# A change to a kernel

A Trainium2 kernel in raw Bass. Each change is traced through the code before it is run; then its result is given, and at the end why.

## The inputs

From the reference program:

~~~python
D_MODEL = 2048
BATCH = 1
SEQ = 256
DEPTH = 2
CTX_LEN = 256
GRID_W = 64
HEAD_DIM = 128
N_HEADS = (D_MODEL // 2) // HEAD_DIM
N_KV_HEADS = N_HEADS // 4
GQA_GROUP = N_HEADS // N_KV_HEADS
Q_WIDTH = N_HEADS * HEAD_DIM
KV_WIDTH = N_KV_HEADS * HEAD_DIM
N_FOURIER_GROUPS = 4
FOURIER_WIDTH = D_MODEL // 2
FOURIER_GROUP_DIM = FOURIER_WIDTH // N_FOURIER_GROUPS
EVEN_IN_WIDTH = FOURIER_WIDTH + Q_WIDTH + 2 * KV_WIDTH
EVEN_MIX_WIDTH = FOURIER_WIDTH + Q_WIDTH
WINDOW = 128
BLOCK = 128
ATTN_SCALE = HEAD_DIM ** -0.5
ROPE_THETA = 10000.0
ROPE_AXIS_DIM = HEAD_DIM // 2
CONV_WIDTH = 3
CONV_DIM = D_MODEL
D_FF = 4 * D_MODEL
N_MOD = 6
NORM_EPS = 1e-6
NEG_INF = -1e30
kernel_name = "hybrid_fourier_swa_shortconv_dit"
_drawn_inputs = setup_inputs
def setup_inputs(seed: int = 0) -> dict:
    key = jax.random.key(seed)
    ks = jax.random.split(key, 16)
    n_att = (DEPTH + 1) // 2
    n_conv = DEPTH // 2
    def nrm(k, shape, fan_in):
        return jax.random.normal(k, shape, jnp.float32) * fan_in ** -0.5
    return {
        "x": jax.random.normal(ks[0], (BATCH, SEQ, D_MODEL), jnp.float32),
        "c": jax.random.normal(ks[1], (BATCH, D_MODEL), jnp.float32),
        "ctx": jax.random.normal(ks[2], (BATCH, CTX_LEN, D_MODEL), jnp.float32),
        "c_ctx": jax.random.normal(ks[3], (D_MODEL,), jnp.float32),
        "w_mod": nrm(ks[4], (DEPTH, D_MODEL, N_MOD * D_MODEL), D_MODEL),
        "b_mod": 0.01 * jax.random.normal(ks[5], (DEPTH, N_MOD * D_MODEL), jnp.float32),
        "norm_gains": 1.0 + 0.01 * jax.random.normal(ks[6], (DEPTH, 4, D_MODEL), jnp.float32),
        "att_w_in": nrm(ks[7], (n_att, D_MODEL, EVEN_IN_WIDTH), D_MODEL),
        "att_sink": jax.random.normal(ks[8], (n_att, N_HEADS), jnp.float32),
        "att_w_out": nrm(ks[9], (n_att, EVEN_MIX_WIDTH, D_MODEL), EVEN_MIX_WIDTH),
        "conv_w_in": nrm(ks[10], (n_conv, D_MODEL, 3 * CONV_DIM), D_MODEL),
        "conv_w": nrm(ks[11], (n_conv, CONV_WIDTH, CONV_DIM), CONV_WIDTH),
        "conv_w_out": nrm(ks[12], (n_conv, CONV_DIM, D_MODEL), CONV_DIM),
        "mlp_w1": nrm(ks[13], (DEPTH, D_MODEL, D_FF), D_MODEL),
        "mlp_w2": nrm(ks[14], (DEPTH, D_FF, D_MODEL), D_FF),
    }
def setup_inputs(seed=0):
    import zlib
    import numpy as np
    out = dict(_drawn_inputs(seed))
    spreads = {}
    factors = {'b_mod': 2.704, 'norm_gains': 3.884, 'att_sink': 8.0}
    for name, (base, spread) in spreads.items():
        noise = np.random.default_rng([zlib.crc32(name.encode()), seed]).standard_normal(out[name].shape)
        drawn = base * np.exp(spread * noise) if base else spread * noise
        out[name] = __import__('jax').numpy.asarray(drawn.astype(out[name].dtype))
    for name, factor in factors.items():
        out[name] = (out[name] * factor).astype(out[name].dtype)
    return out
~~~

## The kernel

This version passes the check below. Parts that the changes do not touch are left out, as marked.

~~~python
from contextlib import ExitStack
import concourse.bass as bass
from concourse import mybir
F32 = mybir.dt.float32
F32R = mybir.dt.float32r
ALU = mybir.AluOpType
ACT = mybir.ActivationFunctionType
AX_X = mybir.AxisListType.X
RADD = bass.bass_isa.ReduceOp.add
P = 128
D = 2048
T = 256
KC = D // P
GW = 256
SLOTS = 4
CPS = KC // SLOTS
HEADS, KV_HEADS, HD = 8, 2, 128
GQA = HEADS // KV_HEADS
FOURIER = D // 2
# ... lines 20 to 24 left out
HALF = D // 2
UNIT = KC
W_START = 0
START_GROUPS = 16
PG_Q, PG_K, PG_V, PG_F = 0, 4, 6, 8
PG_WO = 12
PG_MLP = (20, 116)
PG_CONV = 84
PG_CO = 108
W_Q, W_K, W_V = 64, 80, 84
def slab_of(pg):
    return 4 * pg + 56
# ... lines 37 to 39 left out
U_MID, U_WO, U_MLP0, U_CONV, U_CO, U_MLP1 = 2, 4, 6, 14, 17, 18
HOOKS = ((), (), (), (0,), (1,), (2, 3))
BATCHES = ((0, 1), (1, 1), (2, 2), (4, 4), (8, 4), (12, 4))
def unit_col(u):
    l, v, h = UNITS[u]
    return l * 6 * KC + v * KC + h * (KC // 2)
def backbone_program(nc, x_in, c_in, ctx_in, c_ctx, w_mod, b_mod, gains, att_w_in, sink, att_w_out,
                     conv_w_in, conv_w, conv_w_out, mlp_w1, mlp_w2, tables, out):
    with ExitStack() as ctx:
        def sb(name, shape, dt=F32):
            return ctx.enter_context(nc.sbuf_tensor(name, shape, dt))
        def sem(name):
            return ctx.enter_context(nc.semaphore(name))
# ... lines 53 to 58 left out
        whi = sb("whi", [P, SLOTS, 1024], F32R)
        wlo = sb("wlo", [P, SLOTS, 1024], F32R)
# ... lines 61 to 69 left out
        vt = sb("vt", [P, 12 * KC])
# ... lines 71 to 78 left out
        ps = ctx.enter_context(nc.psum_tensor("ps", [P, 8, 512], F32))
# ... lines 80 to 99 left out
        cgc, cxv, cgb = fq[:, 8:10, :], fq[:, 10:12, :], fq[:, 12:14, :]
# ... lines 101 to 107 left out
        hi_ready, lo_ready, slab_used, m_used = (sem(n) for n in ("hi_ready", "lo_ready", "slab_used", "m_used"))
        b_copied, sum_done, y_part = (sem(n) for n in ("b_copied", "sum_done", "y_part"))
# ... lines 110 to 120 left out
        u_scaled, u_shifted, u_shifted_dve, u_hi, u_ready = (sem(n) for n in (
            "u_scaled", "u_shifted", "u_shifted_dve", "u_hi", "u_ready"))
# ... lines 123 to 130 left out
        relu2_ready, h_hi, h_ready = sem("relu2_ready"), sem("h_hi"), sem("h_ready")
# ... lines 132 to 143 left out
        def _(sp):
            def rows(t):
                return t.rearrange("(c p) -> c p", p=P)
            stage = acc[:, 0, :]
# ... lines 148 to 150 left out
            sp.dma_start(stage[:, 128:256], gains.rearrange("l g (c p) -> (l g c) p", p=P)).then_inc(small_landed, 16)
# ... lines 152 to 154 left out
            sp.dma_start(stage[0:48, 512:640], conv_w.rearrange("a k (c p) -> (a k c) p", p=P)).then_inc(small_landed, 16)
            sp.dma_start(sinkr[:, :], sink).then_inc(small_landed, 16)
            sp.dma_start(fq[:, :, :].rearrange("p c t -> p (c t)").rearrange("p (a d) -> p a d", a=2),
                         x_in[0].rearrange("(a p) d -> p a d", p=P)).then_inc(x_landed, 16)
            def load_slab(w, s, src):
                if not (isinstance(w, int) and w < SLOTS):
                    sp.wait_ge(lo_ready, w - (SLOTS - 1))
                sp.dma_start(raw[:, s, :].rearrange("p (c n) -> p c n", c=CPS), src).then_inc(w_landed[s], 16)
            def w_slab(wt, row0, col0, s):
                return wt[bass.ds(row0 + s * CPS * P, CPS * P), bass.ds(col0, GW)].rearrange("(c p) n -> p c n", p=P)
            def load_unit_slab(m, slot, l, k, col0):
# ... lines 166 to 192 stand in the diff
                    w = W_START + hv * KC + k
                    load_slab(w, w % SLOTS, w_mod[0, k * P:(k + 1) * P, col0:col0 + HALF].rearrange(
                        "p (c n) -> p c n", c=CPS))
                if hv == 0:
                    sp.dma_start(yf.rearrange("p (a d) -> p a d", a=2),
                                 ctx_in[0].rearrange("(a p) d -> p a d", p=P)).then_inc(ctx_landed, 16)
# ... lines 199 to 247 stand in the diff
                    sp.dma_start(out[0, a * P:(a + 1) * P, b * 512:(b + 1) * 512],
                                 ff[:, a * D + b * 512:a * D + (b + 1) * 512]).then_inc(out_stored, 16)
            sp.wait_ge(out_stored, 16 * 8)
        @block.tensor
        def _(pe):
            stage = acc[:, 0, :]
            pe.wait_ge(tab_landed, 16)
            pe.wait_ge(small_landed, 7 * 16)
            for n, col, dst in ((32, 0, 0), (128, 128, 32), (96, 256, 160), (96, 384, 256), (48, 512, 352)):
                last = pe.transpose(ps[:, 3, dst:dst + n], stage[0:n, col:col + 128], ident[0:n, 0:n])
            last.then_inc(small_t, 1)
            pe.matmul(ps[:, 2, 0:HEADS], ones[0:1, :], sinkr[:, :], start=True, stop=True).then_inc(sink_b, 1)
            def turn_input(src, landed, turned, copied, bank):
                pe.wait_ge(landed, 16)
                for i in range(8):
                    if i >= 2:
                        pe.wait_ge(copied, i - 1)
                    for c in range(2):
                        for a in range(2):
                            last = pe.transpose(ps[:, bank + i % 2, c * T + a * P:c * T + (a + 1) * P],
# ... lines 268 to 315 left out
            def group(pg, w0, src, banks, input_waits, src2=None, free=None):
                if not (isinstance(pg, int) and pg < 2):
                    pe.wait_ge(sum_done, pg - 1 if free is None else free)
                for s in range(SLOTS):
                    pe.wait_ge(lo_ready, w0 + (s + 1))
                    for sm_, n in input_waits(s):
                        pe.wait_ge(sm_, n)
                    for c in range(CPS):
                        k = s * CPS + c
                        for m in range(2):
                            for i, inp in enumerate((src,) if src2 is None else (src, src2)):
                                bk = banks[2 * i + m]
                                pe.matmul(ps[:, bk, :], whi[:, s, c * GW + m * P:c * GW + (m + 1) * P], inp[:, k, :],
                                          start=(k == 0), stop=False)
                                last = pe.matmul(ps[:, bk, 0:T], wlo[:, s, c * GW + m * P:c * GW + (m + 1) * P],
# ... lines 331 to 345 stand in the diff
            pe.wait_ge(sum_done, PG_WO)
            pe.wait_ge(rope_step, 4 * 5)
            def scores(un):
                hd, qt = divmod(un, 2)
# ... lines 350 to 353 left out
            def turn_probs(un):
# ... lines 355 to 357 left out
                for kt in range(4):
                    last = pe.transpose(ps[:, 4 + un % 2, kt * P:(kt + 1) * P], prob[un % 2][:, kt * P:(kt + 1) * P],
                                        ident)
                last.then_inc(pt_done, 1)
            def values(hd):
# ... lines 363 to 365 left out
                for kt in range(4):
                    last = pe.matmul(ps[:, 6, (hd % 2) * T:(hd % 2 + 1) * T],
# ... lines 368 to 406 left out
            def boundary_sums(j, n_sq):
                pe.wait_ge(ssq_done, 8 * (j + 1))
                for m in range(2):
                    last = pe.matmul(ps[:, 6, 0:T], ones, ssq[:, m, :], start=(m == 0), stop=(m == 1))
                last.then_inc(norm_sum, 1)
                if n_sq:
                    sums_of_squares(7, 8 + 4 * j)
            def mlp_groups(l):
# ... lines 415 to 438 stand in the diff
                          lambda s: [(conv_ready, 2 * (s + 1))])
            boundary_sums(2, 4)
            mlp_groups(1)
            boundary_sums(3, 0)
            for b in range(4):
                pe.wait_ge(x_step, 13 + b)
                for a in range(2):
# ... lines 446 to 448 left out
                    for c in range(4):
                        last = pe.transpose(ps[:, n % 4, c * P:(c + 1) * P], x[:, 4 * b + c, a * P:(a + 1) * P], ident)
                    last.then_inc(out_t, 1)
        @block.scalar
        def _(act):
            def hi(w, s):
                act.wait_ge(w_landed[s], w * 4 + (16 - 4 * s) if not isinstance(w, int) else 16 * (w // SLOTS + 1))
                if not (isinstance(w, int) and w < SLOTS):
                    act.wait_ge(slab_used, w - (SLOTS - 1))
                act.activation(whi[:, s, :], raw[:, s, :], ACT.Copy).then_inc(hi_ready, 1)
            def his(w0):
                for s in range(SLOTS):
                    hi(w0 + s, s)
# ... lines 462 to 517 left out
            def modulate(n0, xr, mt, gs, shift, hooks):
                for b, (c0, n) in enumerate(BATCHES):
# ... lines 520 to 523 left out
                    for c in range(mine):
                        last = act.activation(mt[b % 2][:, c, :], xr[b % 2][:, c, :], ACT.Identity,
                                              scale=gs[:, c0 + c], bias=shift[:, c0 + c])
# ... lines 527 to 535 left out
            def context_high(b):
                act.wait_ge(c_scaled, b + 1)
                for c in range(4 * b, 4 * b + 4):
                    last = act.activation(fq[:, c, :], fq[:, c, :], ACT.Identity, scale=modc_col(0, 1)[:, c],
                                          bias=modc_col(1, 1)[:, c])
                last.then_inc(c_shifted, 1)
                act.wait_ge(c_shifted, b + 1)
                act.activation(h[:, 4 * b:4 * b + 4, 0:T], fq[:, 4 * b:4 * b + 4, :], ACT.Copy).then_inc(c_hi, 1)
            def right_half(pg, bank, w_end):
                act.wait_ge(slab_used, w_end)
# ... lines 546 to 555 stand in the diff
            right_half(PG_K + 1, 4, W_K + 4)
# ... lines 557 to 577 stand in the diff
                act.wait_ge(negm_ready, un + 1)
                if un >= 2:
                    act.wait_ge(pt_done, un - 1)
                act.activation(sm[:, 2, un:un + 1], nsink[:, 0, hd:hd + 1], ACT.Exp, bias=sm[:, 1, un:un + 1])
                act.activation(prob[un % 2], ps[:, un % 3, :], ACT.Exp, bias=sm[:, 1, un:un + 1], scale=SCALE,
                               accum_out=sm[:, 3, un:un + 1]).then_inc(p_ready, 1)
            def probs_turned(un):
# ... lines 585 to 588 left out
                act.activation(probT[hd % 2][:, :, qt * P:(qt + 1) * P],
                               ps[:, 4 + un % 2, :].rearrange("p (k q) -> p k q", k=4), ACT.Copy).then_inc(pt_copied, 1)
# ... lines 591 to 618 left out
            def y_squares(pg, i):
                act.wait_ge(sum_done, pg + 1)
                act.activation(sq, y[:, bass.ds(i * 2, 2), :], ACT.Square).then_inc(ysq_ready, 1)
                act.wait_ge(ysq_ready, y_count(pg) + i + 1)
                for m in range(2):
                    c = bass.ds(i * 2 + m, 1)
                    last = act.activation(y[:, c, :], y[:, c, :], ACT.Copy, scale=der[:, 0, c])
                last.then_inc(yg_ready, 1)
# ... lines 627 to 637 stand in the diff
                act.wait_ge(sq_used, 12 + 4 * j)
# ... lines 639 to 645 stand in the diff
                    def f(pg, i):
                        act.wait_ge(relu2_ready, q * 8 + i + (32 * l + 1))
                        act.activation(h[:, bass.ds(i * 2, 2), 0:T], relu2, ACT.Copy).then_inc(h_hi, 1)
                    return f
                def quarter(q, after2, opened=False):
                    stage(pg0, 8, h_high(q), q, opened)
                    stage(pg0 + 8, 8, after2, q)
                quarter(0, lambda pg, i: None, opened=True)
# ... lines 654 to 663 stand in the diff
                pg0 += 48
                with act.Fori(0, 3) as b:
                    for j in range(2):
                        his(b * 8 + (w0 + 4 * j + 4))
                        right_half(b * 2 + (pg0 + j), 2 * j, b * 8 + (w0 + 4 * j + 4))
                        after(b * 2 + (pg0 + j), b * 2 + j)
                his(w0 + 28)
                right_half(pg0 + 6, 0, w0 + 28)
                after(pg0 + 6, 6)
# ... lines 673 to 687 stand in the diff
            triple(0, opened=True)
            with act.Fori(1, 8) as t:
# ... lines 690 to 699 stand in the diff
                act.activation(ff[:, a * D + b * 512:a * D + (b + 1) * 512], ps[:, n % 4, :], ACT.Copy).then_inc(out_copied, 1)
        @block.vector
        def _(dve):
            def lo(w, s):
                dve.wait_ge(hi_ready, w + 1)
                dve.tensor_tensor(wlo[:, s, :], raw[:, s, :], whi[:, s, :], ALU.subtract).then_inc(lo_ready, 1)
            def los(w0):
                for s in range(SLOTS):
                    lo(w0 + s, s)
# ... lines 709 to 720 left out
            def unit_slabs(m0, un, k0, js, parity):
                for j in js:
                    m_parity[0], unit_parity[0] = j % 2, parity
                    unit_slab(m0 + j, un, k0 + j)
            def finish_unit(un, col):
                dve.wait_ge(unit_masked, un + 1)
                if not (isinstance(un, int) and un == 0):
                    dve.wait_ge(mod_ready, un)
                dve.tensor_reduce(t8[:, :], red[:, :].rearrange("p (c f) -> p c f", f=P), AX_X,
                                  ALU.add).then_inc(unit_read, 1)
                dve.wait_ge(unit_read, un + 1)
                dve.tensor_tensor(vt[:, bass.ds(col, KC // 2)], t8[:, :], bT[:, bass.ds(col, KC // 2)],
                                  ALU.add).then_inc(mod_ready, 1)
# ... lines 734 to 805 left out
            def context_low(b):
                c = fq[:, 4 * b:4 * b + 4, :]
                dve.tensor_tensor(c, c, stat[:, 3, :].unsqueeze(1).broadcast_to([P, 4, T]), ALU.mult).then_inc(c_scaled, 1)
                dve.wait_ge(c_hi, b + 1)
                dve.tensor_tensor(h[:, 4 * b:4 * b + 4, T:2 * T], c, h[:, 4 * b:4 * b + 4, 0:T],
                                  ALU.subtract).then_inc(c_ready, 1)
            def add_halves(pg, bank, dst):
                dve.wait_ge(b_copied, pg + 1)
                dve.tensor_tensor(dst, ps[:, bank:bank + 2, 0:T], tmp[:, :, :], ALU.add).then_inc(sum_done, 1)
            def rope(pg, r, dst):
                dve.wait_ge(sum_done, pg + 1)
                for a, b in ((0, 32), (32, 0), (64, 96), (96, 64)):
                    last = dve.tensor_copy(qsw[a:a + 32], qs[b:b + 32])
                last.then_inc(rope_step, 1)
                dve.wait_ge(rope_step, r * 4 + 1)
                dve.tensor_tensor(qs, qs, cosT.unsqueeze(1).broadcast_to([P, 2, T]), ALU.mult).then_inc(rope_step, 1)
                dve.tensor_tensor(qsw, qsw, sinT.unsqueeze(1).broadcast_to([P, 2, T]), ALU.mult).then_inc(rope_step, 1)
# ... lines 823 to 842 stand in the diff
            add_halves(PG_K + 1, 4, kT[:, :, T:2 * T])
            att_group(5)
            add_halves(PG_V, 2, vsum[:, :, 0:T])
            add_halves(PG_V + 1, 6, vsum[:, :, T:2 * T])
# ... lines 847 to 870 stand in the diff
                dve.tensor_copy(v[:, :, kv * HD:(kv + 1) * HD],
                                ps[:, 4 + kv, :].rearrange("p (k d) -> p k d", k=4)).then_inc(v_ready, 1)
            def row_max(un):
                hd, qt = divmod(un, 2)
# ... lines 875 to 878 left out
                dve.tensor_reduce(sm[:, 0, un:un + 1], ps[:, un % 3, :], AX_X, ALU.max).then_inc(max_ready, 1)
# ... lines 880 to 882 left out
            def normalize(un):
                dve.wait_ge(p_ready, un + 1)
                col = slice(un, un + 1)
# ... lines 886 to 925 left out
            def take_y(j):
                def f(pg, bank, i):
                    add_halves(pg, bank, y[:, bass.ds(i * 2, 2), :])
                    add_squares(i + 8 * j, j)
                return f
            open_y(0, 2 * KC, KC)
            stage(PG_WO, 4, U_WO, 4, take_y(0), u_par=0)
            finish_unit(3, unit_col(3))
            def take_y_second(j):
                def f(pg, bank, i):
# ... lines 936 to 944 stand in the diff
                def scale_y(b):
                    dve.wait_ge(yg_ready, 8 * j + min(2 * b + 2, 8))
                    dve.tensor_tensor(chunks(y, b), chunks(y, b), stat[:, 1, :].unsqueeze(1).broadcast_to([P, 4, T]),
                                      ALU.mult).then_inc(y_scaled, 1)
                scale_y(0)
                for b in range(4):
                    if b < 3:
                        scale_y(b + 1)
                    dve.wait_ge(y_scaled, 4 * j + b + 1)
# ... lines 954 to 959 stand in the diff
                dve.scalar_tensor_tensor(out=der[:, 1, :], in0=vt[:, scale:scale + KC], scalar=1.0,
                                         in1=gT[:, gain:gain + KC], op0=ALU.add, op1=ALU.mult).then_inc(gs_ready, 1)
                dve.wait_ge(gs_ready, j + 1)
# ... lines 963 to 969 stand in the diff
                    def f(pg, bank, i):
                        n = q * 8 + i + 32 * l
                        add_halves(pg, bank, tsum)
                        dve.wait_ge(sum_done, pg + 1)
# ... lines 974 to 977 left out
                        dve.tensor_tensor(h[:, bass.ds(i * 2, 2), T:2 * T], relu2, h[:, bass.ds(i * 2, 2), 0:T],
                                          ALU.subtract).then_inc(h_ready, 1)
                        dve.wait_ge(h_ready, n + 1)
# ... lines 981 to 990 left out
                def quarter(q, un, n_m, col, take2, first=False):
                    stage(pg0, 8, un, n_m, take_h(q), q, 0, first)
                    if n_m and not first:
                        finish_unit(un - 1, col - 8)
                    stage(pg0 + 8, 8, un + 1, n_m, take2, q, 1)
                    if n_m:
                        finish_unit(un, col)
                quarter(0, u0, 2, unit_col(u0), lambda pg, bank, i: add_halves(pg, bank, y[:, bass.ds(i * 2, 2), :]),
                        first=True)
                with dve.Fori(0, 2) as q:
                    quarter(q + 1, q * 2 + (u0 + 2), loop_units, q * KC + unit_col(8), add_to_y(q + 1))
                def take_last(pg, bank, i):
# ... lines 1003 to 1005 left out
                if loop_units:
                    finish_unit(u0 + 5, unit_col(u0 + 5))
                else:
                    finish_unit(u0 + 1, unit_col(u0 + 1))
# ... lines 1010 to 1017 stand in the diff
                    for j in range(2):
                        los(b * 8 + (w1 + 4 * j + 4))
                        take_last(b * 2 + (pg1 + j), 2 * j, b * 2 + j)
# ... lines 1021 to 1030 stand in the diff
            def triple(t, t0, un, n_m, opened=False):
# ... lines 1032 to 1040 stand in the diff
                    if j == 1:
                        dve.wait_ge(sum_done, pg + 1)
                        dve.tensor_tensor(zpad[:, :, 1:T + 1], cgc, cxv, ALU.mult).then_inc(conv_step, 1)
                        dve.wait_ge(conv_step, step + 1)
                        for tap, wait in ((1, 2), (0, 3), (2, 4)):
                            for m in range(2):
                                z = zpad[:, m, tap:tap + T]
                                w_tap = cwT[:, bass.ds(t * 2 + (tap * KC + 2 * t0 + m), 1)]
                                if tap == 1:
                                    last = dve.tensor_scalar(cy[:, m, :], z, w_tap, None, ALU.mult)
                                else:
                                    last = dve.scalar_tensor_tensor(out=cy[:, m, :], in0=z, scalar=w_tap,
                                                                    in1=cy[:, m, :], op0=ALU.mult, op1=ALU.add)
                            last.then_inc(conv_step, 1)
                            dve.wait_ge(conv_step, step + wait)
                hc = bass.ds(t * 2 + 2 * t0, 2)
                dve.wait_ge(sum_done, pg + 1)
                dve.tensor_tensor(cv, cgb, cy, ALU.mult).then_inc(conv_step, 1)
                dve.wait_ge(conv_step, step + 5)
                dve.wait_ge(v_hi, t + (t0 + 1))
                dve.tensor_tensor(h[:, hc, T:2 * T], cv, h[:, hc, 0:T], ALU.subtract).then_inc(conv_ready, 1)
                dve.wait_ge(conv_ready, t + (t0 + 1))
            for t0, n_t, un, n_m in CONV_PARTS:
                if t0 == 0:
                    triple(0, 0, un, n_m, opened=True)
                with dve.Fori(1 if t0 == 0 else 0, n_t) as t:
# ... lines 1067 to 1077 stand in the diff
            pool.wait_ge(row_t, 4)
            for i in range(2):
                pool.memset(acc[:, i, :], 0.0).then_inc(acc_zeroed, 1)
            for un in range(len(UNITS)):
                pool.wait_ge(m_used, UNIT * (un + 1))
# ... lines 1083 to 1087 left out
                pool.tensor_tensor(r, r, ident.unsqueeze(1).broadcast_to([P, KC // 2, P]), ALU.mult).then_inc(unit_masked, 1)
# ... lines 1089 to 1092 left out
def conv_unit_slabs(i, n_m):
    return range(i * n_m // 12, (i + 1) * n_m // 12)
# ... lines 1095 to 1134 left out
~~~

## The check

Each version is built for the chip and then run in the instruction-level simulator with its race detector on. The run must end, and the outputs must be finite and agree with the reference within bounds. A version can fail by a data race, a semaphore race, a deadlock, NaN or inf, wrong values, a read of memory that it has not written, or a refusal by the build. The simulator fills memory that was never written with NaN and refuses most reads of bytes that still belong to an earlier tile.

## Change 1, to the kernel above

~~~diff
--- before.py
+++ after.py
@@ -166,27 +166,33 @@
                 if not (isinstance(m, int) and m < 2):
                     sp.wait_ge(m_used, m - 1)
                 sp.dma_start(mraw[:, slot, :], w_mod[l, bass.ds(k * P, P), bass.ds(col0, HALF)]).then_inc(m_landed[slot], 16)
-            def group_and_units(w0, wt, row0, col0, m0, k0, l, mcol, n_m):
+            def group_slabs(wt, row0, col0):
+                return lambda s: w_slab(wt, row0, col0, s)
+            def pair_slabs(wt, row0, col0, half):
+                return lambda i: w_slab(wt, row0, col0 + i % 2 * GW, 2 * half + i // 2)
+            def group_and_units(w0, source, m0, k0, l, mcol, n_m):
                 for s in range(SLOTS):
-                    if wt is not None:
-                        load_slab(w0 + s, s, w_slab(wt, row0, col0, s))
+                    if source is not None:
+                        load_slab(w0 + s, s, source(s))
                     for j in range(s * n_m // SLOTS, (s + 1) * n_m // SLOTS):
                         load_unit_slab(m0 + j, j % 2, l, k0 + j, mcol)
-            def stage_loads(w0, wt, row0, col0, n, m0, k_per_group, l, mcol, ahead):
+            def stage_loads(w0, wt, row0, col0, n, m0, k_per_group, l, mcol, ahead, opened=False):
                 km = k_per_group
-                def pair(b):
+                def pair(b, first=False):
                     for j in range(2):
-                        group_and_units(w0 + b * 8 + 4 * (j + 1), wt, row0, col0 + (b * 2 + (j + 1)) * GW,
+                        source = (pair_slabs(wt, row0, col0, 1) if first and j == 0
+                                  else group_slabs(wt, row0, col0 + (b * 2 + (j + 1)) * GW))
+                        group_and_units(w0 + b * 8 + 4 * (j + 1), source,
                                         m0 + b * (2 * km) + j * km, b * (2 * km) + j * km, l, mcol, km)
-                if n == 4:
-                    pair(0)
-                else:
-                    with sp.Fori(0, n // 2 - 1) as b:
+                if n == 4 or opened:
+                    pair(0, opened)
+                if n > 4:
+                    with sp.Fori(1 if opened else 0, n // 2 - 1) as b:
                         pair(b)
                 b = n // 2 - 1
-                group_and_units(w0 + (8 * b + 4), wt, row0, col0 + (2 * b + 1) * GW, m0 + 2 * b * km, 2 * b * km,
-                                l, mcol, km)
-                group_and_units(w0 + (8 * b + 8), *ahead, m0 + (2 * b + 1) * km, (2 * b + 1) * km, l, mcol, km)
+                group_and_units(w0 + (8 * b + 4), group_slabs(wt, row0, col0 + (2 * b + 1) * GW), m0 + 2 * b * km,
+                                2 * b * km, l, mcol, km)
+                group_and_units(w0 + (8 * b + 8), ahead, m0 + (2 * b + 1) * km, (2 * b + 1) * km, l, mcol, km)
             for hv in range(4):
                 col0 = (1 - hv // 2) * D + (hv % 2) * HALF
                 for k in range(KC):
@@ -199,49 +205,56 @@
             wi, wo = att_w_in[0], att_w_out[0]
             mcol = lambda un: UNITS[un][1] * D + UNITS[un][2] * HALF
             for s in range(SLOTS):
-                load_slab(W_Q + s, s, w_slab(wi, 0, 1024, s))
+                load_slab(W_Q + s, s, pair_slabs(wi, 0, FOURIER, 0)(s))
             sp.wait_ge(sq_used, 8)
             m = 0
             for i, (wt, col0) in enumerate([(wi, 1280), (wi, 1536), (wi, 1792), (wi, 2048), (wi, 2304), (wi, 0),
                                             (wi, 256), (wi, 512), (wi, 768), (wo, 0)]):
                 n_m = UNIT_SHARE[i]
-                group_and_units(W_Q + 4 * (i + 1), wt, 0, col0, m, m % UNIT, 0, mcol(m // UNIT), n_m)
+                source = pair_slabs(wi, 0, FOURIER, 1) if i == 0 else group_slabs(wt, 0, col0)
+                group_and_units(W_Q + 4 * (i + 1), source, m, m % UNIT, 0, mcol(m // UNIT), n_m)
                 m += n_m
             for un in (U_MID, U_MID + 1):
                 for k in range(KC):
                     load_unit_slab(UNIT * un + k, k % 2, 0, k, mcol(un))
-            stage_loads(slab_of(PG_WO), wo, 0, 0, 4, UNIT * U_WO, 4, 0, mcol(U_WO), (wo, 0, 4 * GW))
+            stage_loads(slab_of(PG_WO), wo, 0, 0, 4, UNIT * U_WO, 4, 0, mcol(U_WO),
+                        group_slabs(wo, 0, 4 * GW))
             stage_loads(slab_of(PG_WO + 4), wo, 0, 4 * GW, 4, UNIT * (U_WO + 1), 4, 0, mcol(U_WO + 1),
-                        (mlp_w1[0], 0, 0))
+                        pair_slabs(mlp_w1[0], 0, 0, 0))
             def mlp_loads(l, u0, loop_units, ahead):
                 w1, w2 = mlp_w1[l], mlp_w2[l]
                 w0 = slab_of(PG_MLP[l])
-                def quarter(q, un, n_m, ml, mc1, mc2, nxt):
-                    stage_loads(w0 + q * 64, w1, 0, q * D, 8, un * UNIT, n_m, ml, mc1, (w2, q * D, 0))
+                def quarter(q, un, n_m, ml, mc1, mc2, nxt, opened=False):
+                    stage_loads(w0 + q * 64, w1, 0, q * D, 8, un * UNIT, n_m, ml, mc1, group_slabs(w2, q * D, 0), opened)
                     stage_loads(w0 + q * 64 + 32, w2, q * D, 0, 8, un * UNIT + UNIT, n_m, ml, mc2, nxt)
-                quarter(0, u0, 2, l, 5 * D, 5 * D + HALF, (w1, 0, D))
+                quarter(0, u0, 2, l, 5 * D, 5 * D + HALF, group_slabs(w1, 0, D), opened=True)
                 with sp.Fori(0, 2) as q:
-                    quarter(q + 1, q * 2 + (u0 + 2), loop_units, 1, q * D, q * D + HALF, (w1, 0, (q + 2) * D))
+                    quarter(q + 1, q * 2 + (u0 + 2), loop_units, 1, q * D, q * D + HALF,
+                            group_slabs(w1, 0, (q + 2) * D))
                 quarter(3, u0 + 6, loop_units, 1, 2 * D, 2 * D + HALF, ahead)
-            mlp_loads(0, U_MLP0, 2, (conv_w_in[0], 0, D))
             ci = conv_w_in[0]
-            def triple_loads(t, t0, w0, m0, k0, l, col, n_m, nxt_w, nxt_col):
+            mlp_loads(0, U_MLP0, 2, lambda i: w_slab(ci, 0, (1 + i % 2) * D, i // 2))
+            def triple_loads(t, t0, w0, m0, k0, l, col, n_m, nxt_w, nxt_col, opened=False):
                 for j, (wt, col0) in enumerate(((ci, t * GW + (t0 * GW + 2 * D)), (ci, t * GW + t0 * GW),
                                                  (nxt_w, nxt_col))):
                     for s in range(SLOTS):
-                        load_slab(w0 + (4 * (j + 1) + s), s, w_slab(wt, 0, col0, s))
+                        source = (w_slab(ci, 0, (1 + s % 2) * D, 2 + s // 2) if opened and j == 0
+                                  else w_slab(wt, 0, col0, s))
+                        load_slab(w0 + (4 * (j + 1) + s), s, source)
                         for i in conv_unit_slabs(4 * j + s, n_m):
                             load_unit_slab(m0 + i, i % 2, l, k0 + i, col)
             w0 = slab_of(PG_CONV)
             for t0, n_t, un, n_m in CONV_PARTS:
                 whole = n_t if t0 + n_t < 8 else n_t - 1
-                with sp.Fori(1, whole + 1) as t:
+                if t0 == 0:
+                    triple_loads(0, 0, w0, UNIT * un, 0, 1, mcol(un), n_m, ci, D + GW, opened=True)
+                with sp.Fori(2 if t0 == 0 else 1, whole + 1) as t:
                     triple_loads(t, t0 - 1, t * 12 + (w0 + 12 * (t0 - 1)), t * n_m + (UNIT * un - n_m),
                                  t * n_m - n_m, 1, mcol(un), n_m, ci, t * GW + (D + t0 * GW))
             triple_loads(7, 0, w0 + 84, UNIT * un + 7 % n_t * n_m, 7 % n_t * n_m, 1, mcol(un), n_m, conv_w_out[0], 0)
             co = conv_w_out[0]
-            stage_loads(slab_of(PG_CO), co, 0, 0, 8, UNIT * U_CO, 2, 1, mcol(U_CO), (mlp_w1[1], 0, 0))
-            mlp_loads(1, U_MLP1, 0, (None, 0, 0))
+            stage_loads(slab_of(PG_CO), co, 0, 0, 8, UNIT * U_CO, 2, 1, mcol(U_CO), pair_slabs(mlp_w1[1], 0, 0, 0))
+            mlp_loads(1, U_MLP1, 0, None)
             for b in range(4):
                 for a in range(2):
                     sp.wait_ge(out_copied, 2 * b + a + 1)
@@ -331,15 +344,36 @@
                                                  inp[:, k, 0:T], start=False, stop=(k == KC - 1))
                         if c == CPS - 1:
                             last.then_inc(slab_used, 1)
-            u_waits = lambda base: (lambda s: [(u_ready, base + s + 3)])
+            def open_pair(pg0, w0, src, base):
+                first_batch = [0, 1, 2, 2]
+                for i in range(2):
+                    if pg0:
+                        pe.wait_ge(sum_done, pg0 - 1 + i)
+                for i in range(2 * SLOTS):
+                    s, g = divmod(i, 2)
+                    pe.wait_ge(lo_ready, w0 + i + 1)
+                    if g == 0 and s:
+                        pe.wait_ge(u_ready, base + s + 3)
+                    for c in range(CPS):
+                        k = s * CPS + c
+                        if i == 0 and (c == 0 or first_batch[c] > first_batch[c - 1]):
+                            pe.wait_ge(u_ready, base + first_batch[c] + 1)
+                        for m in range(2):
+                            cols = slice(c * GW + m * P, c * GW + (m + 1) * P)
+                            pe.matmul(ps[:, 2 * g + m, :], whi[:, i % SLOTS, cols], src[:, k, :],
+                                      start=(k == 0), stop=False)
+                            last = pe.matmul(ps[:, 2 * g + m, 0:T], wlo[:, i % SLOTS, cols], src[:, k, 0:T],
+                                             start=False, stop=(k == KC - 1))
+                    last.then_inc(slab_used, 1)
             def stage_groups(pg0, n, src, input_waits, w0=None):
                 with pe.Fori(0, n // 2) as b:
                     for j in range(2):
                         w = (slab_of(pg0) if w0 is None else w0) + 4 * j
                         pe_pg = b * 2 + (pg0 + j)
                         group(pe_pg, b * 8 + w, src, (2 * j, 2 * j + 1), input_waits)
-            for i in range(4):
-                group(PG_Q + i, W_Q + 4 * i, u, (2 * (i % 2), 2 * (i % 2) + 1), u_waits(0) if i == 0 else lambda s: [])
+            open_pair(PG_Q, W_Q, u, 0)
+            for i in range(2, 4):
+                group(PG_Q + i, W_Q + 4 * i, u, (2 * (i % 2), 2 * (i % 2) + 1), lambda s: [])
             group(PG_K, W_K, u, (0, 1, 4, 5), lambda s: [(c_ready, s + 1)], h)
             group(PG_V, W_V, u, (2, 3, 6, 7), lambda s: [], h, free=4)
             stage_groups(PG_F, 4, u, lambda s: [])
@@ -415,24 +449,30 @@
                 pg0 = PG_MLP[l]
                 u0 = (6, 18)[l]
                 h0 = 32 * l
-                def quarter(q):
+                def quarter(q, opened=False):
                     for part, src in ((0, u), (1, h)):
-                        waits = u_waits(u0) if part == 0 else (lambda s: [(h_ready, q * 8 + (h0 + 2 * (s + 1)))])
-                        with pe.Fori(0, 4) as b:
+                        waits = (lambda s: []) if part == 0 else (lambda s: [(h_ready, q * 8 + (h0 + 2 * (s + 1)))])
+                        first = opened and part == 0
+                        if first:
+                            open_pair(pg0, slab_of(pg0), u, u0)
+                        with pe.Fori(1 if first else 0, 4) as b:
                             for j in range(2):
                                 pg = q * 16 + b * 2 + (pg0 + 8 * part + j)
                                 group(pg, q * 64 + b * 8 + (slab_of(pg0) + 32 * part + 4 * j), src,
                                       (2 * j, 2 * j + 1), waits)
-                quarter(0)
+                quarter(0, opened=True)
                 with pe.Fori(0, 2) as q:
                     quarter(q + 1)
                 quarter(3)
             boundary_sums(0, 4)
             mlp_groups(0)
             boundary_sums(1, 4)
-            with pe.Fori(0, 8) as t:
+            open_pair(PG_CONV, slab_of(PG_CONV), u, 12)
+            group(PG_CONV + 2, slab_of(PG_CONV + 2), u, (4, 5), lambda s: [])
+            with pe.Fori(1, 8) as t:
                 for j in range(3):
-                    group(t * 3 + (PG_CONV + j), t * 12 + (slab_of(PG_CONV) + 4 * j), u, (2 * j, 2 * j + 1), u_waits(12))
+                    group(t * 3 + (PG_CONV + j), t * 12 + (slab_of(PG_CONV) + 4 * j), u, (2 * j, 2 * j + 1),
+                          lambda s: [])
             with pe.Fori(0, 4) as b:
                 for j in range(2):
                     group(b * 2 + (PG_CO + j), b * 8 + slab_of(PG_CO + j), h, (2 * j, 2 * j + 1),
@@ -546,10 +586,21 @@
                 if not (isinstance(pg, int) and pg == 0):
                     act.wait_ge(sum_done, pg)
                 act.activation(tmp[:, :, :], ps[:, bank:bank + 2, T:2 * T], ACT.Copy).then_inc(b_copied, 1)
-            for i in range(4):
-                if i:
-                    his(W_Q + 4 * i + 4)
-                context_high(i)
+            def open_halves(pg0, w0, after):
+                for s in range(SLOTS - 1):
+                    hi(w0 + 8 + s, s)
+                right_half(pg0, 0, w0 + 7)
+                after(0)
+                hi(w0 + 11, 3)
+                right_half(pg0 + 1, 2, w0 + 8)
+                after(1)
+            context_high(0)
+            open_halves(PG_Q, W_Q, lambda i: context_high(1) if i else None)
+            context_high(2)
+            for i in range(2, 4):
+                his(W_Q + 4 * i + 4)
+                if i == 2:
+                    context_high(3)
                 right_half(PG_Q + i, 2 * (i % 2), W_Q + 4 * i + 4)
             his(W_V)
             right_half(PG_K, 0, W_K + 4)
@@ -557,21 +608,23 @@
             his(slab_of(PG_F))
             right_half(PG_V, 2, W_V + 4)
             right_half(PG_V + 1, 6, W_V + 4)
-            def stage(pg0, n, after, q=None, opened=False):
+            def stage(pg0, n, after, q=None, opened=False, closing=False):
                 w0 = slab_of(pg0)
-                def pair(b, ready):
+                def pair(b, last=False):
                     for j in range(2):
                         pg, w = b * 2 + (pg0 + j), b * 8 + (w0 + 4 * j)
                         if q is not None:
                             pg, w = q * 16 + pg, q * 64 + w
-                        if not (ready and j == 0):
+                        if not (last and j == 1):
                             his(w + 4)
                         right_half(pg, 2 * j, w + 4)
                         after(pg, b * 2 + j)
                 if opened:
-                    pair(0, True)
-                with act.Fori(1 if opened else 0, n // 2) as b:
-                    pair(b, False)
+                    open_halves(pg0, w0, lambda i: after(pg0 + i, i))
+                with act.Fori(1 if opened else 0, n // 2 - closing) as b:
+                    pair(b)
+                if closing:
+                    pair(n // 2 - 1, last=True)
             stage(PG_F, 4, lambda pg, i: None)
             def probabilities(un):
                 hd = un // 2
@@ -627,11 +680,12 @@
             y_stage = [0]
             def y_count(pg):
                 return 8 * y_stage[0]
-            def boundary(j, shift, hooks):
+            def boundary(j, shift, w0=None):
                 act.wait_ge(norm_sum, j + 1)
                 root(stat[:, 0, :], 6)
                 if shift is None:
                     return
+                his(w0)
                 for b in range(4):
                     act.wait_ge(x_step, 4 * j + b + 1)
                     square(8 + 4 * j + b, xf[:, b * 1024:(b + 1) * 1024])
@@ -639,7 +693,7 @@
                 root(stat[:, 2, :], 7)
                 act.wait_ge(gs_ready, j + 1)
                 modulate(6 + 6 * j, late_xr, late_mt, der[:, 1, :].unsqueeze(2), vt[:, shift:shift + KC].unsqueeze(2),
-                         hooks)
+                         lambda s: hi(w0 + 4 + s, s))
             def mlp(l):
                 pg0 = PG_MLP[l]
                 def h_high(q):
@@ -654,10 +708,10 @@
                 with act.Fori(0, 2) as q:
                     quarter(q + 1, lambda pg, i: None)
                 y_stage[0] = 1 + 2 * l
+                stage(pg0, 8, h_high(3), 3)
                 if l == 0:
-                    quarter(3, y_squares)
+                    stage(pg0 + 8, 8, y_squares, 3, closing=True)
                 else:
-                    stage(pg0, 8, h_high(3), 3)
                     stage_end(pg0 + 8, y_squares)
             def stage_end(pg0, after):
                 w0 = slab_of(pg0) + 192
@@ -673,15 +727,16 @@
                 right_half(pg0 + 7, 2, w0 + 32)
                 after(pg0 + 7, 7)
             act.wait_ge(gg_ready, 1)
-            stage(PG_WO, 8, y_squares)
-            boundary(0, 3 * KC, lambda s: hi(slab_of(PG_MLP[0]) + 4 + s, s))
+            stage(PG_WO, 8, y_squares, closing=True)
+            boundary(0, 3 * KC, slab_of(PG_MLP[0]))
             mlp(0)
-            boundary(1, 6 * KC, lambda s: hi(slab_of(PG_CONV) + 4 + s, s))
+            boundary(1, 6 * KC, slab_of(PG_CONV))
             def triple(t, opened=False):
-                for j in range(3):
+                if opened:
+                    open_halves(PG_CONV, slab_of(PG_CONV), lambda i: None)
+                for j in range(2 if opened else 0, 3):
                     pg, w = t * 3 + (PG_CONV + j), t * 12 + (slab_of(PG_CONV) + 4 * j)
-                    if not (opened and j == 0):
-                        his(w + 4)
+                    his(w + 4)
                     right_half(pg, 2 * j, w + 4)
                 act.wait_ge(conv_step, t * 5 + 5)
                 act.activation(h[:, bass.ds(t * 2, 2), 0:T], cv, ACT.Copy).then_inc(v_hi, 1)
@@ -690,10 +745,10 @@
                 triple(t)
             act.wait_ge(gg_ready, 3)
             y_stage[0] = 2
-            stage(PG_CO, 8, y_squares)
-            boundary(2, 6 * KC + 3 * KC, lambda s: hi(slab_of(PG_MLP[1]) + 4 + s, s))
+            stage(PG_CO, 8, y_squares, closing=True)
+            boundary(2, 6 * KC + 3 * KC, slab_of(PG_MLP[1]))
             mlp(1)
-            boundary(3, None, None)
+            boundary(3, None)
             for n in range(8):
                 b, a = divmod(n, 2)
                 act.wait_ge(out_t, n + 1)
@@ -823,20 +878,31 @@
                 dve.wait_ge(rope_step, r * 4 + 3)
                 dve.tensor_tensor(dst, qs, qsw, ALU.add).then_inc(rope_step, 1)
                 dve.wait_ge(rope_step, r * 4 + 4)
-            def att_group(i):
+            def att_group(i, before_last=None):
                 m0 = sum(UNIT_SHARE[:i])
                 n_m = UNIT_SHARE[i]
                 for s in range(SLOTS):
+                    if s == SLOTS - 1 and before_last:
+                        before_last()
                     if i:
                         lo(W_Q + 4 * i + 4 + s, s)
                     for j in range(s * n_m // SLOTS, (s + 1) * n_m // SLOTS):
                         m = m0 + j
                         unit_slabs(m, m // UNIT, m % UNIT, (0,), m // UNIT)
-            for i in range(4):
-                att_group(i)
-                context_low(i)
+            def take_q(i):
                 add_halves(PG_Q + i, 2 * (i % 2), qs)
                 rope(PG_Q + i, i, qh[:, 2 * i:2 * i + 2, :])
+            att_group(0)
+            context_low(0)
+            att_group(1, before_last=lambda: take_q(0))
+            context_low(1)
+            take_q(1)
+            context_low(2)
+            for i in range(2, 4):
+                att_group(i)
+                if i == 2:
+                    context_low(3)
+                take_q(i)
             att_group(4)
             add_halves(PG_K, 0, qs)
             rope(PG_K, 4, kT[:, :, 0:T])
@@ -847,24 +913,39 @@
             for i in range(4):
                 att_group(6 + i)
                 add_halves(PG_F + i, 2 * (i % 2), fq[:, 2 * i:2 * i + 2, :])
-            def stage(pg0, n, un, n_m, take, q=None, u_par=0, opened=False):
+            def stage(pg0, n, un, n_m, take, q=None, u_par=0, opened=False, closing=None):
                 w0 = slab_of(pg0)
-                def pair(b, ready):
+                def units(b, j, s):
+                    js = range(s * n_m // SLOTS, (s + 1) * n_m // SLOTS)
+                    if js:
+                        unit_slabs(un * UNIT + (b * (2 * n_m) + j * n_m), un, b * (2 * n_m) + j * n_m, js, u_par)
+                def pair(b, last=False):
                     for j in range(2):
                         pg, w = b * 2 + (pg0 + j), b * 8 + (w0 + 4 * j + 4)
                         if q is not None:
                             pg, w = q * 16 + pg, q * 64 + w
+                        if last and j == 1:
+                            closing()
+                            take(pg, 2 * j, b * 2 + j)
                         for s in range(SLOTS):
-                            if not (ready and j == 0):
+                            if not (last and j == 1):
                                 lo(w + s, s)
-                            js = range(s * n_m // SLOTS, (s + 1) * n_m // SLOTS)
-                            if js:
-                                unit_slabs(un * UNIT + (b * (2 * n_m) + j * n_m), un, b * (2 * n_m) + j * n_m, js, u_par)
-                        take(pg, 2 * j, b * 2 + j)
+                            units(b, j, s)
+                        if not (last and j == 1):
+                            take(pg, 2 * j, b * 2 + j)
                 if opened:
-                    pair(0, True)
-                with dve.Fori(1 if opened else 0, n // 2) as b:
-                    pair(b, False)
+                    for s in range(SLOTS):
+                        units(0, 0, s)
+                    for s in range(SLOTS):
+                        if s == SLOTS - 1:
+                            take(pg0, 0, 0)
+                        lo(w0 + 8 + s, s)
+                        units(0, 1, s)
+                    take(pg0 + 1, 2, 1)
+                with dve.Fori(1 if opened else 0, n // 2 - (closing is not None)) as b:
+                    pair(b)
+                if closing:
+                    pair(n // 2 - 1, last=True)
             finish_unit(0, unit_col(0))
             for kv in range(KV_HEADS):
                 dve.wait_ge(v_t, kv + 1)
@@ -936,9 +1017,8 @@
                     add_halves(pg, bank, y[:, bass.ds(i * 2 + 8, 2), :])
                     add_squares(i + (8 * j + 4), j)
                 return f
-            stage(PG_WO + 4, 4, U_WO + 1, 4, take_y_second(0), u_par=1)
-            finish_unit(4, unit_col(4))
-            def boundary(j, scale, gain, last_unit, hooks, shift=None):
+            stage(PG_WO + 4, 4, U_WO + 1, 4, take_y_second(0), u_par=1, closing=lambda: finish_unit(4, unit_col(4)))
+            def boundary(j, scale, gain, last_unit, shift=None, w0=None):
                 reciprocal_root(3 + 2 * j, 0)
                 def chunks(t, b):
                     return t[:, 4 * b:4 * b + 4, :]
@@ -954,6 +1034,7 @@
                     dve.tensor_tensor(chunks(x, b), chunks(x, b), chunks(y, b), ALU.add).then_inc(x_step, 1)
                 if scale is None:
                     return
+                los(w0)
                 if last_unit is not None:
                     finish_unit(last_unit, unit_col(last_unit))
                 dve.wait_ge(mod_ready, MOD_NEEDED[j])
@@ -963,7 +1044,7 @@
                 reciprocal_root(4 + 2 * j, 2)
                 dve.wait_ge(x_step, 4 * j + 4)
                 modulate(6 + 6 * j, stat[:, 3, :], late_xr, late_mt, der[:, 1, :].unsqueeze(2),
-                         vt[:, shift:shift + KC].unsqueeze(2), hooks)
+                         vt[:, shift:shift + KC].unsqueeze(2), lambda s: lo(w0 + 4 + s, s))
             def mlp(l, u0, loop_units):
                 pg0 = PG_MLP[l]
                 def take_h(q):
@@ -1010,8 +1091,8 @@
                 dve.wait_ge(mod_ready, (8, 20)[l])
                 open_y(1 + 2 * l, l * 6 * KC + 5 * KC, l * 4 * KC + 3 * KC)
                 if l == 0:
-                    stage(pg0 + 8, 8, u0 + 7, loop_units, take_last, 3, 1)
-                    finish_unit(u0 + 6, unit_col(u0 + 6))
+                    stage(pg0 + 8, 8, u0 + 7, loop_units, take_last, 3, 1,
+                          closing=lambda: finish_unit(u0 + 6, unit_col(u0 + 6)))
                     return
                 pg1, w1 = pg0 + 56, slab_of(pg0 + 56)
                 with dve.Fori(0, 3) as b:
@@ -1021,10 +1102,10 @@
                 los(w1 + 28)
                 take_last(pg1 + 6, 0, 6)
                 take_last(pg1 + 7, 2, 7)
-            boundary(0, 4 * KC, 2 * KC, 5, lambda s: lo(slab_of(PG_MLP[0]) + 4 + s, s), 3 * KC)
+            boundary(0, 4 * KC, 2 * KC, 5, 3 * KC, slab_of(PG_MLP[0]))
             mlp(0, U_MLP0, 2)
             L1, G1 = 6 * KC, 4 * KC
-            boundary(1, L1 + KC, G1, None, lambda s: lo(slab_of(PG_CONV) + 4 + s, s), L1)
+            boundary(1, L1 + KC, G1, None, L1, slab_of(PG_CONV))
             dve.memset(zpad[:, :, 0:1], 0.0)
             dve.memset(zpad[:, :, T + 1:T + 2], 0.0).then_inc(z_edges, 1)
             dve.wait_ge(z_edges, 1)
@@ -1032,9 +1113,14 @@
                 for j, dst in enumerate((cgc, cxv, cgb)):
                     pg = t * 3 + (PG_CONV + 3 * t0 + j)
                     w = t * 12 + (slab_of(PG_CONV) + 12 * t0 + 4 * j + 4)
+                    if opened and j == 0:
+                        for s in range(SLOTS):
+                            unit_slabs(un * UNIT, un, 0, conv_unit_slabs(s, n_m), un % 2)
+                        continue
                     for s in range(SLOTS):
-                        if not (opened and j == 0):
-                            lo(w + s, s)
+                        if opened and j == 1 and s == SLOTS - 1:
+                            add_halves(pg - 1, 0, cgc)
+                        lo(w + s, s)
                         unit_slabs(un * UNIT + t * n_m, un, t * n_m, conv_unit_slabs(4 * j + s, n_m), un % 2)
                     add_halves(pg, 2 * j, dst)
                     step = t * 5 + 5 * t0
@@ -1067,11 +1153,10 @@
                     triple(t, t0, un, n_m)
                 finish_unit(un - 1, unit_col(un - 1))
             open_y(2, L1 + 2 * KC, G1 + KC)
-            stage(PG_CO, 8, U_CO, 2, take_y(2), u_par=1)
-            finish_unit(16, unit_col(16))
-            boundary(2, L1 + 4 * KC, G1 + 2 * KC, 17, lambda s: lo(slab_of(PG_MLP[1]) + 4 + s, s), L1 + 3 * KC)
+            stage(PG_CO, 8, U_CO, 2, take_y(2), u_par=1, closing=lambda: finish_unit(16, unit_col(16)))
+            boundary(2, L1 + 4 * KC, G1 + 2 * KC, 17, L1 + 3 * KC, slab_of(PG_MLP[1]))
             mlp(1, U_MLP1, 0)
-            boundary(3, None, None, None, None)
+            boundary(3, None, None, None)
         @block.gpsimd
         def _(pool):
             pool.wait_ge(small_t, 1)
~~~

### Trace

1. Hunks in order.
   - SP: slab sources become functions. `pair_slabs` interleaves two groups, and `stage_loads` gains `opened`. The Q, MLP and conv openings load interleaved slabs.
   - PE: `open_pair` fills banks 0,1 and 2,3 together. It is used for Q, both MLPs and conv; conv group +2 moves out of its loop.
   - ACT: `open_halves`, `closing`, and `his(w0)` moved into `boundary`; the order of `context_high` changes.
   - DVE: `take_q`, `before_last`, and `units` split out. `closing` takes the last group before its units, and `los(w0)` moves into `boundary`.
   - Semaphores touched include `lo_ready`, `hi_ready`, `slab_used`, `sum_done`, `b_copied`, `u_ready`, `m_used`, `c_*`.

2. Slab contents. PE uses `s, g = divmod(i, 2)` with `whi[:, i % SLOTS, cols]`. SP sends `col0 + i % 2 * GW` and `2 * half + i // 2`. For i=0..3 with half 0: (g,s) = (0,0),(1,0),(0,1),(1,1). For i=4..7 with half 1: (0,2),(1,2),(0,3),(1,3). These match. Q columns are 1024 and 1280, and the following load at i=1 is 1536, group Q2. MLP: half 0 comes as `ahead` and half 1 in `pair(0, True)` at w0+4; j=1 loads `col0 + 2*GW` at w0+8, which is group 2. `Fori(1, 3)` then covers b=1,2 and the tail takes b=3.

3. Conv contents. `(1 + i % 2) * D` gives columns D and 2D, the cgc and cxv groups; half 1 uses `2 + s // 2`. Then j=1 loads column 0 (cgb), and j=2 loads D+GW for triple 1. The loop now starts at t=2 for `t0 == 0`, so its first trip is triple index 1 at slab w0+12 with units from `UNIT*un + n_m`. That continues the count. `ci` is assigned before the lambda that uses it. `pair_slabs(mlp_w1[1], 0, 0, 0)` feeds MLP 1, and `None` skips the end.

4. Do PE's u waits cover every chunk? In i=0 the waits are base+1, base+2, base+3 at c=0,1,2, and c=3 shares batch 2. `BATCHES` puts chunks 0, 1, 2-3 in batches 0,1,2. s=1,2,3 wait base+4,5,6 at g=0; g=1 follows on PE. Bases 0, 6, 12, 18 match `6 + 6 * j`. Later MLP and conv groups drop the wait but follow the base+6 wait in PE's order. Covered.

5. Can the hooks in `modulate` block? hi(w0+4) needs `slab_used` w0+1, met with u_ready base+3, and hook 0 stands at batch 3. hi(w0+5) needs w0+2: still only base+3. hi(w0+6) and hi(w0+7) need w0+3 and w0+4, met with base+4; their hooks stand at batch 5. The old single group needed base+4, 5, 6. Every requirement is now equal or weaker. `his(w0)` and `los(w0)` precede `modulate` on their own engines.

6. Where do slabs w0..w0+3 come from at a boundary? SP loads them in the `ahead` call, interleaved with the last units. Slab w0+s waits for `lo_ready` w0+s-3, i.e. the last group's slabs, done by DVE in j=0 of the last pair. The units wait on `m_used`, which DVE raises before `boundary`. PE's last group needs neither. ACT's `his(w0)` needs `slab_used` up to w0, all from the finished group. DVE's root and x updates need ACT's root, which precedes `his(w0)`. No cycle.

7. MLP opening, w0=136. ACT does hi(144),(145),(146) needing `slab_used` 141, 142, 143; then `right_half(20, 0, 143)`, then `h_high`, which needs DVE's relu2. DVE does lo(144..146), then `take(pg0, 0, 0)` before lo(147). ACT's hi(147) comes after `h_high`, so had DVE done lo(147) first it would hang; the `s == SLOTS - 1` test prevents that. ACT's `right_half(21, 2, 144)` waits `sum_done` 21, raised by that take. PE slab 143 is group 21's last, group 20's last is slab 142, so 143 and 144 are the right counts. Group 22 waits `sum_done` 21 before reusing banks 0,1.

8. Unit slots in that opening. SP issues unit slabs 96 and 97 with slabs 140..143. They wait `m_used` 95 and 96, finished before the boundary, so the loads feeding the hooks are not held. Unit slabs 98, 99 wait 97, 98; DVE handles 96, 97 before lo(144). Conv keeps its old interleave, with `conv_unit_slabs(s, n_m)` on both sides for j=0.

9. Attention. ACT: `context_high(0)`, hi(72..74), `right_half(0)`, hi(75), `right_half(1)`, `context_high(1)`, `context_high(2)`, his(76), `context_high(3)`. DVE: group-0 units, `context_low(0)`, lo(72..74), `take_q(0)`, lo(75), `context_low(1)`, `take_q(1)`, `context_low(2)`, lo(76..79), `context_low(3)`, `take_q(2)`.
   - `c_scaled` 2 comes after lo(75), whose hi does not depend on `context_high(1)`.
   - `right_half(1)` needs `sum_done` 1 from `take_q(0)`, which needs only `b_copied` 1.
   - hi(76) needs `slab_used` 73: PE group 2 needs `sum_done` 1 and `lo_ready` 73, both earlier.
   - `rope` ends by waiting for its own step r*4+4, so the next write of `qs` is safe.

   PE reads `h` only from PG_K on, gated by `c_ready`. The chain runs through.

10. Is an earlier write to banks 2,3 in Q safe? With pg0=0 `open_pair` waits on no `sum_done`, and group 1 now starts after batch 2 instead of batch 5. The Trainium skill warns that two engines in one bank and quadrant raise a collision, so a reader still in bank 2 or 3 would matter. The `turn_input` calls and copies are left out. The printed `sp.wait_ge(sq_used, 8)` stands before slabs 68 on, which the batch-3 hook and thus Q's completion require. Boundaries number squares from 8, so the eight squares of x and context are used before those loads. That does not by itself order batch 2, but PE's turning and start sums precede the Q groups in its program. The copy waits for the last two turns are in unseen lines; nothing printed shows an outstanding reader.

11. Conv opening. DVE j=0 does units and `continue`s; j=1 takes pg-1 into `cgc` at s=3 before lo(w0+11), then `cxv`, then the product. ACT order hi(8..10), `right_half(84)`, hi(11), `right_half(85)` agrees. PE group 86 in banks 4,5 waits `sum_done` 85, raised by the first take. The first `right_half` needs w0+7 and therefore base+6, so `cgc` cannot be written during the modulation of u.

12. Banks and flags. `open_pair` waits `sum_done` pg0-1 and pg0, freeing groups pg0-2 and pg0-1. Each of the four accumulators has its own bank, with start at k=0 over the full 512 columns. A start clears the bits of its own bank only, so interleaving cannot disturb another sum. ACT reading banks 0,1 while PE writes 2,3 involves different banks.

13. `closing` calls: finish_unit(4) in unit 5's stage, (12) in 13's, (16) in 17's. Each named unit had its 16 slabs before that stage. `mod_ready` keeps order: 5 and 17 finish in the boundary, 13 in the first conv part. ACT covers 3 loop pairs plus pair 3; integer indices are legal for `bass.ds`. The `None` signatures of `boundary(3, ...)` match on both engines and return before `his` and `los`.

14. Weighing. Slab order, counts and cross-engine waits agree at each opening and closing. The riskiest new access is the early write of banks 2,3 in Q, only partly closed by `sp.wait_ge(sq_used, 8)` and PE's order. The riskiest ordering is ACT's relu2 wait against lo(w0+11), closed by `if s == SLOTS - 1: take(pg0, 0, 0)`. The forecast is a pass, with a bank race in the unprinted start as the main reserve.

Verdict before the run: it passes the check (chance of passing: 85 in 100).

### Result

The version passed the check.

## Why change 1 passed

A near version deadlocked:

~~~text
DeadlockException: Deadlock detected!
simulate(): machine quiescent with 50 timeline(s) still parked — deadlock:
  core 0 I-11574: parked on SemWait { wait: SyncWait { sync_type: semaphore, id: 110, ant_name: Some("hi_ready"), wait_mode: sem_ge_imm, wait_value: Some(76), wait_reg: None }, receive_overhead_ns: 7 }
  core 0 I-15548: parked on SemWait { wait: SyncWait { sync_type: semaphore, id: 113, ant_name: Some("m_used"), wait_mode: sem_ge_imm, wait_value: Some(16), wait_reg: None }, receive_overhead_ns: 35 }
[cut]
~~~

From that version to this one:

~~~diff
--- before.py
+++ after.py
@@ -596,5 +596,6 @@
                 after(1)
             context_high(0)
-            open_halves(PG_Q, W_Q, lambda pg: context_high(1 + pg))
+            open_halves(PG_Q, W_Q, lambda i: context_high(1) if i else None)
+            context_high(2)
             for i in range(2, 4):
                 his(W_Q + 4 * i + 4)
~~~

The opening of Q could most easily have broken here. ACT runs `open_halves`, and its `after(0)` stands before `hi(w0 + 11, 3)`, which is slab 75 with `W_Q` = 64. `context_high(1)` waits for `c_scaled` 2. DVE raises that in `context_low(1)`, which follows all of `att_group(1)`, including `lo` of slab 75 and its wait for `hi_ready` 76.

The lambda `context_high(1) if i else None` keeps `context_high(1)` behind `hi` of slab 75, so `hi_ready` reaches 76 first. On the DVE side `before_last=lambda: take_q(0)` raises `sum_done` 1 before that `lo`, which lets ACT's second half and PE's group 2 go on.

The near version passed `context_high(1 + pg)`, so `after(0)` called `context_high(1)` ahead of slab 75. Its message shows a wait on `hi_ready` for 76, exactly `lo` of slab 75. ACT's opposite wait on `c_scaled` is not in the printed part of the message and follows from the code. The `m_used` 16 wait is likely Pool's first, `UNIT * (un + 1)` with `un` = 0, starved because DVE stopped. The rule, from the code and the message, is that each engine's waits stand in its program order, so the two orders must not cross.

The trace in hindsight. The forecast was right. Step 9 decided it: it lists ACT's and DVE's orders and notes that `c_scaled` 2 comes after `lo` of slab 75, "whose hi does not depend on `context_high(1)`". That is the edge the near version closed into a cycle. Step 7 closes the same kind of crossing for the MLP with `s == SLOTS - 1`. Step 10 rested on left-out turning and copy lines and left the early use of banks 2 and 3 open. Step 8 takes from unseen lines where `m_used` rises. The run settles these doubts for the simulator only; what the chip would do in banks 2 and 3 is not run.

To carry over. When a change interleaves two groups and moves callbacks between the high and low halves, write out each engine's order and check that no callback waits on work the other engine does only after a slab this engine has yet to produce.
